# A change to a kernel

A Trainium2 kernel in Tile. Each change is traced through the code before it is run; then its result is given, and at the end why.

## The inputs

From the reference program:

~~~python
D_MODEL = 1024
BATCH = 1
SEQ = 256
DEPTH = 2
CHUNK = 64
Q_BLOCK = 128
EPS = 1e-6
NEG = -1e30
FOX_HEADS = 4
FOX_DIM = 64
DIFF_HEADS = 4
DIFF_QK = 64
DIFF_V = 2 * DIFF_QK
MLA_HEADS = 4
MLA_NOPE = 64
MLA_ROPE = 32
MLA_V = 64
MLA_Q_RANK = 256
MLA_KV_RANK = 128
ROPE_THETA = 10000.0
D_FF = 2816
CONV_W = 3
MIX_WIDTH = FOX_HEADS * FOX_DIM + DIFF_HEADS * DIFF_V + MLA_HEADS * MLA_V
IN_SIZES = (FOX_HEADS * FOX_DIM, FOX_HEADS * FOX_DIM, FOX_HEADS * FOX_DIM, FOX_HEADS,
            DIFF_HEADS * 2 * DIFF_QK, DIFF_HEADS * 2 * DIFF_QK, DIFF_HEADS * DIFF_V,
            MLA_Q_RANK, MLA_KV_RANK, MLA_ROPE)
IN_COLS = sum(IN_SIZES)
RET_HEAD_DIM = 128
RET_WIDTH = D_MODEL // 2
RET_HEADS = RET_WIDTH // RET_HEAD_DIM
HGRN_HEAD_DIM = 128
HGRN_WIDTH = D_MODEL - RET_WIDTH
HGRN_HEADS = HGRN_WIDTH // HGRN_HEAD_DIM
MIX_WIDTH_2 = RET_WIDTH + HGRN_WIDTH
IN_WIDTHS = [RET_WIDTH] * 4 + [HGRN_WIDTH] * 5
IN_COLS_2 = sum(IN_WIDTHS)
RET_CHUNK = 128
HGRN_CHUNK = 64
def setup_inputs(seed=0):
    out = dict(first_inputs(seed))
    for name, value in second_inputs(seed + 1).items():
        if name != "x":
            out[name + "_2"] = value
    return out
def setup_inputs(seed=0):
    import zlib
    import numpy as np
    out = dict(_drawn_inputs(seed))
    spreads = {}
    factors = {'q_norm_g': 8.0,
     'kv_norm_g': 6.026,
     'ret_norm_g_2': 3.542,
     'hgrn_norm_g_2': 3.692,
     'lower_bounds_2': 5.873,
     'norm2_g_2': 2.732,
     'final_norm_g_2': 2.824}
    for name, (base, spread) in spreads.items():
        noise = np.random.default_rng([zlib.crc32(name.encode()), seed]).standard_normal(out[name].shape)
        drawn = base * np.exp(spread * noise) if base else spread * noise
        out[name] = __import__('jax').numpy.asarray(drawn.astype(out[name].dtype))
    for name, factor in factors.items():
        out[name] = (out[name] * factor).astype(out[name].dtype)
    return out
~~~

## The kernel

This version passes the check below. Parts that the changes do not touch are left out, as marked.

~~~python
import math
from contextlib import ExitStack
import numpy as np
import concourse.bass as bass
import concourse.tile as tile
from concourse import mybir
from concourse._compat import with_exitstack
F32 = mybir.dt.float32
F32R = mybir.dt.float32r
U8 = mybir.dt.uint8
AF = mybir.ActivationFunctionType
OP = mybir.AluOpType
AX = mybir.AxisListType
PSUM = bass.MemoryType.PSUM
T = 256
D = 1024
# ... lines 17 to 19 left out
EPS = 1e-6
BIG = 3.0e38
R_LN1, R_LN2, R_DIFF, R_QN, R_KVN = 0, 16, 32, 34, 38
R_N1, R_N2, R_RET, R_HGRN, R_LB = 40, 56, 72, 80, 88
N_ROWS = 96
def host_constants():
# ... lines 26 to 29 left out
    c["ident"] = np.eye(128, dtype=f)
    c["tri"] = np.stack([(p[:, None] + 128 * m <= t[None, :]) for m in range(2)], 1).astype(f)
# ... lines 32 to 51 left out
    lg = np.log1p(-(2.0 ** (-5.0 - np.arange(4))))
    e = np.abs(np.arange(384)[None, :] - 128 - p[:, None])
    c["decay"] = np.stack([np.exp(lg[h] * e) * 128.0 ** -0.5 for h in range(4)], 1).astype(f)
    c["level"] = np.stack([(p[:, None] // (2 * h) == p[None, :] // (2 * h)) & (p[:, None] // h != p[None, :] // h)
                           for h in (1, 2, 4, 8, 16, 32, 64)], 1).astype(f)
    c["iota32"] = np.broadcast_to(np.arange(32, dtype=f), (128, 32))
# ... lines 58 to 77 stand in the diff
    def pool(self, ctx, name, bufs=1, **kw):
        return ctx.enter_context(self.tc.tile_pool(name=name, bufs=bufs, reuse_waits="tile", **kw))
    def nm(self, s):
        self.n += 1
        return f"{s}_{self.n}"
    def til(self, P, shape, tag, bufs=1, dt=F32):
        return P.tile(shape, dt, tag=tag, name=self.nm(tag), bufs=bufs)
    def acc(self):
        return self.pa.tile([128, 512], F32, tag="acc", name=self.nm("acc"))
    def mm(self):
        return self.pm.tile([128, 512], F32, tag="mm", name=self.nm("mm"))
    def small(self, n, tag="sm"):
        return self.S.tile([128, n], F32, tag=f"{tag}{n}", name=self.nm("sm"))
    def col(self, r):
        return self.pc[:, r:r + 1]
    def ring(self, ctx, name, size, **kw):
        self.RAW, self.ring_size, self.ring_next = self.pool(ctx, name, **kw), size, 0
    def raw(self, src, kc, n):
        t = self.RAW.tile([128, kc, n], F32, tag=f"raw{self.ring_next % self.ring_size}", name=self.nm("raw"))
# ... lines 97 to 99 left out
    def split_w(self, src, kc, n):
        nc = self.nc
        raw = self.raw(src, kc, n)
        u = kc // 2
        parts = []
        for i in range(2):
            h = self.W.tile([128, u, n], F32R, tag="w", name=self.nm("wh"))
            l = self.W.tile([128, u, n], F32R, tag="w", name=self.nm("wl"))
            r = raw[:, i * u:i * u + u]
            nc.scalar.copy(h, r)
            nc.vector.tensor_sub(l, r, h.bitcast(F32))
            parts.append((h, l))
        return lambda k: (parts[k // u][0][:, k % u], parts[k // u][1][:, k % u])
    def split_x(self, h, l, src, scale=None):
        nc = self.nc
        if scale is None:
            nc.scalar.copy(h, src)
            nc.vector.tensor_sub(l, src, h.bitcast(F32))
        else:
            nc.scalar.activation(h, src, AF.Copy, scale=scale)
            nc.vector.scalar_tensor_tensor(l, src, scale, h.bitcast(F32), OP.mult, OP.subtract)
    def mm_T(self, out, w, ft, x, kc=8):
        nc = self.nc
        for k in range(kc):
            wh, wl = w(k)
            xh, xl = x(k)
            a, b = wh[:, ft * 128:ft * 128 + 128], wl[:, ft * 128:ft * 128 + 128]
            nc.tensor.matmul(out, lhsT=a, rhs=xh, start=k == 0, stop=False)
            nc.tensor.matmul(out, lhsT=a, rhs=xl, start=False, stop=False)
            nc.tensor.matmul(out, lhsT=b, rhs=xh, start=False, stop=k == kc - 1)
    def mm_tok(self, out, x, m, w, c0, n, start, stop):
        nc = self.nc
        (wh, wl), (xh, xl) = w, x
        a, b = xh[:, m * 128:m * 128 + 128], xl[:, m * 128:m * 128 + 128]
# ... lines 134 to 153 stand in the diff
        return r
    def token_rstd(self, m, junk):
        nc = self.nc
        ss = self.small(2, "ss")
        for n in range(2):
            c = slice(n * 512, n * 512 + 512)
            nc.scalar.activation(junk[:, c], self.x[:, m, c], AF.Square, scale=D ** -0.5, accum_out=ss[:, n:n + 1])
        ms = self.small(1)
        nc.vector.scalar_tensor_tensor(ms, ss[:, 0:1], EPS, ss[:, 1:2], OP.add, OP.add)
        return self.rpow(ms, 1)
    def token_norm(self, P):
        nc = self.nc
        xs = self.til(P, [128, 2, D], "xs")
        for m in range(2):
            r = self.token_rstd(m, xs[:, m])
            for n in range(2):
                c = slice(n * 512, n * 512 + 512)
                nc.vector.tensor_scalar(xs[:, m, c], self.x[:, m, c], r, None, OP.mult)
        return xs
    def transposed(self, xs):
        for kk in range(KD // 2):
            ps = self.mm()
            for m in range(2):
                for j in range(2):
                    k = kk * 2 + j
                    self.nc.tensor.transpose(ps[:, j * T + m * 128:j * T + m * 128 + 128],
                                             xs[:, m, k * 128:k * 128 + 128], self.ident)
            for j in range(2):
                yield kk * 2 + j, ps[:, j * T:j * T + T]
    def norm_T(self, P, row):
        xs = self.token_norm(P)
        xh = self.til(P, [128, KD, T], "xh", dt=F32R)
        xl = self.til(P, [128, KD, T], "xl", dt=F32R)
        for k, ps in self.transposed(xs):
            self.split_x(xh[:, k], xl[:, k], ps, self.col(row + k))
        return lambda k: (xh[:, k], xl[:, k])
    def setup(self):
        nc, a, C = self.nc, self.a, self.C
        self.x = C.tile([128, 2, D], F32, name="x_res")
        for m in range(2):
            nc.sync.dma_start(self.x[:, m], a["x"][0, m * 128:m * 128 + 128, :])
        self.ident = C.tile([128, 128], F32, name="ident")
# ... lines 196 to 212 stand in the diff
        return t
    def setup_a(self, P):
        nc, a = self.nc, self.a
        q = nc.sync
        self.alibi = self.const(P, "alibi", [128, 4, 384])
        self.cmask = self.const(P, "cmask", [128, 384])
        self.rope_a = self.const(P, "rope_a", [128, 2, 2, 64])
        self.tri = self.const(P, "tri", [128, 2, T])
        self.fmask = self.const(P, "fmask", [128, 384])
        lam = P.tile([128, 2, 4, 64], F32, name="lam_in")
        for j, nme in enumerate(("lam_q1", "lam_k1", "lam_q2", "lam_k2")):
            s = a[nme]
            q.dma_start(lam[:, :, j, :], bass.AP(tensor=s.tensor, offset=s.offset, ap=[[0, 128], [64, 2], [1, 64]]))
        fb = a["fgate_b"]
        self.fb = P.tile([128, 2, 4], F32, name="fgate_b")
        q.dma_start(self.fb, bass.AP(tensor=fb.tensor, offset=fb.offset, ap=[[0, 128], [4, 2], [1, 4]]))
        pr = P.tile([128, 2, 2, 64], F32, name="lam_pr")
        lv = lam.rearrange("p l (a b) d -> p l a b d", b=2)
        nc.vector.tensor_tensor(pr, lv[:, :, :, 0, :], lv[:, :, :, 1, :], OP.mult)
        sm = P.tile([128, 4], F32, name="lam_s")
        nc.vector.tensor_reduce(sm, pr.rearrange("p l a d -> p (l a) d"), AX.X, OP.add)
        ex = P.tile([128, 4], F32, name="lam_e")
        nc.scalar.activation(ex, sm, AF.Exp)
        exv = ex.rearrange("p (l a) -> p l a", a=2)
        self.lam = P.tile([128, 2], F32, name="lam")
        nc.vector.tensor_sub(self.lam, exv[:, :, 0], exv[:, :, 1])
        self.dg = P.tile([128, 2], F32, name="diff_g")
        for l in range(2):
            li = 0.8 - 0.6 * math.exp(-0.3 * l)
            nc.vector.tensor_scalar(self.lam[:, l:l + 1], self.lam[:, l:l + 1], li, None, OP.add)
            nc.vector.tensor_scalar(self.dg[:, l:l + 1], self.col(R_DIFF + l), 1.0 - li, None, OP.mult)
    def setup_conv(self, P, A):
        nc, a = self.nc, self.a
# ... lines 246 to 252 stand in the diff
                c = (l * 4 + j) * 44
                nc.tensor.transpose(ps[:, c:c + 44], crow[:, j, :], self.ident[:44, :44])
        nc.vector.tensor_copy(self.cv.rearrange("p a b c -> p (a b c)"), ps[:, :352])
    def softmax(self, A, ps, bias, tag):
# ... lines 257 to 263 stand in the diff
                                           OP.add, OP.min, accum_out=mx[:, m:m + 1])
            nc.scalar.activation(p[:, c:c + n], ns[:, c:c + n], AF.Exp, bias=mx[:, m:m + 1], scale=-1.0,
                                 accum_out=rs[:, m:m + 1])
        return p, rs
    def transpose_p(self, A, p):
        nc = self.nc
        ps = self.mm()
        for b in range(3):
            nc.tensor.transpose(ps[:, b * 128:b * 128 + 128], p[:, b * 128:b * 128 + 128], self.ident)
        pt = self.til(A, [128, 384], "pt", 3)
        nc.scalar.copy(pt, ps[:, :384])
        return pt
    def mixer_a(self, i, A, CA):
        nc, a = self.nc, self.a
        w_in = a["w_in"][i]
        X = self.norm_T(self.X, R_LN1 + i * 8)
        tile_ = lambda shape, tag, bufs=1, dt=F32: self.til(A, shape, tag, bufs, dt)
        QT = ((0, 128), (128, 256))
        o_pairs = {}
        def pair(k0):
# ... lines 284 to 367 stand in the diff
            for h in hs:
                ps = self.mm()
                nc.tensor.matmul(ps[:, 0:128], lhsT=q(h)[:, 0:128], rhs=k(h)[:, 0:128], start=True, stop=True)
                nc.tensor.matmul(ps[:, 128:384], lhsT=q(h)[:, 128:256], rhs=k(h), start=True, stop=True)
                sm.append(self.softmax(A, ps, bias, "0"))
            yield
            pts = []
            for p, rs in sm:
                ri = self.small(2)
                nc.vector.reciprocal(ri, rs)
                for m, (c, n) in enumerate(QT):
                    nc.vector.tensor_scalar(p[:, c:c + n], p[:, c:c + n], ri[:, m:m + 1], None, OP.mult)
                pts.append(self.transpose_p(A, p))
            yield
            po = self.mm()
            for kb in range(2):
                for j, h in enumerate(hs):
# ... lines 385 to 387 left out
            oh, ol = pair(k0)
            self.split_x(oh[:, pr], ol[:, pr], po[:, :T])
        def attend_diff(h):
            P2 = []
            for j in range(2):
                ps = self.mm()
                qT_, kT_ = dq[64 * j:64 * j + 64, h], dk[64 * j:64 * j + 64, h]
                nc.tensor.matmul(ps[:, 0:128], lhsT=qT_[:, 0:128], rhs=kT_[:, 0:128], start=True, stop=True)
                nc.tensor.matmul(ps[:, 128:384], lhsT=qT_[:, 128:256], rhs=kT_, start=True, stop=True)
                P2.append(self.softmax(A, ps, self.alibi[:, h], str(j)))
            yield
            (p1, r1), (p2, r2) = P2
            i1, i2 = self.small(2), self.small(2)
# ... lines 401 to 403 left out
            for m, (c, n) in enumerate(QT):
# ... lines 405 to 407 left out
            pt = self.transpose_p(A, p1)
            yield
            po = self.mm()
            v = lambda m: dv[:, m, h * 128:h * 128 + 128]
# ... lines 412 to 414 left out
            ss = self.small(2, "ss")
            od = tile_([128, 2, 128], "od", 2)
            for m in range(2):
                nc.scalar.activation(od[:, m], po[:, m * 128:m * 128 + 128], AF.Square, scale=128.0 ** -0.5,
                                     accum_out=ss[:, m:m + 1])
            nc.vector.tensor_copy(od.rearrange("p a b -> p (a b)"), po[:, :T])
            ms = self.small(2)
            nc.vector.tensor_scalar(ms, ss, EPS, None, OP.add)
            r = self.rpow(ms, 2)
            yield
            for m in range(2):
                nc.vector.tensor_scalar(od[:, m], od[:, m], r[:, m:m + 1], None, OP.mult)
            ps = self.mm()
            for m in range(2):
                nc.tensor.transpose(ps[:, m * 128:m * 128 + 128], od[:, m], self.ident)
            oh, ol = pair(2 + h // 2 * 2)
            self.split_x(oh[:, h % 2], ol[:, h % 2], ps[:, :T], self.dg[:, i:i + 1])
        mla = lambda pr: attend(6, pr, lambda h: qT[:, h], lambda h: kT[:, h], self.cmask,
# ... lines 433 to 484 stand in the diff
            for k in range(2):
                for m in range(2):
                    for n in range(2):
                        self.mm_tok(acc[m][n], X(k), m, W(k), n * 512, 512, first and k == 0, False)
            return
        for m in range(2):
            for n in range(2):
                for k in range(2):
                    self.mm_tok(acc[m][n], X(k), m, W(k), n * 512, 512, False, k == 1)
                xv = self.x[:, m, n * 512:n * 512 + 512]
                nc.vector.tensor_add(xv, xv, acc[m][n])
    def rope_a_apply(self, A, dst, src, which, m, nh):
        nc = self.nc
        tab = self.rope_a[:, which, m]
        bc = lambda c0, n: tab[:, None, c0:c0 + n].to_broadcast([128, nh, n])
        t = self.til(A, [128, nh, 32], f"rope{nh}", 2)
        nc.vector.tensor_tensor(t[:, :, 0:16], src[:, :, 16:32], bc(32, 16), OP.mult)
        nc.vector.tensor_tensor(t[:, :, 16:32], src[:, :, 0:16], bc(48, 16), OP.mult)
        nc.vector.tensor_tensor(dst, src, bc(0, 32), OP.mult)
        nc.vector.tensor_add(dst, dst, t)
    def ff_a(self, i, A):
        nc, a = self.nc, self.a
        w_up, w_down = a["w_up"][i], a["w_down"][i]
        X = self.norm_T(self.X, R_LN2 + i * 8)
        acc = [[self.acc() for n in range(2)] for m in range(2)]
        NB = DFF // 256
        def up(b):
            ps, y = [], []
            for s in range(2):
                w = self.split_w(w_up[:, s * DFF + b * 256:s * DFF + b * 256 + 256]
                                 .rearrange("(k p) c -> p k c", p=128), 8, 256)
                ps.append(self.mm())
                for j in range(2):
                    self.mm_T(ps[s][:, j * T:j * T + T], w, j, X)
                y.append(self.til(A, [128, 2, T], f"y{s}", 2))
                for j in range(2):
                    ft = s * 22 + b * 2 + j
                    cw = lambda r: self.cv[:, i, r, ft:ft + 1]
# ... lines 523 to 527 left out
            hh = self.til(A, [128, 2, T], "hh", 2, F32R)
# ... lines 529 to 582 left out
    def mixer_b(self, i, A):
        nc, a = self.nc, self.a
        w_in = a["w_in_2"][i]
        X = self.norm_T(self.X, R_N1 + i * 8)
        tile_ = lambda shape, tag, bufs=1, dt=F32: self.til(A, shape, tag, bufs, dt)
# ... lines 588 to 590 left out
        for d, c0 in ((1, 2560), (0, 3072)):
            for half in range(2):
                ps = self.proj_T(w_in, c0 + 256 * half, X)
                hs = slice(2 * half, 2 * half + 2)
                pv = ps.rearrange("p (h t) -> p h t", h=2)
# ... lines 596 to 605 left out
        for half in range(2):
# ... lines 607 to 609 left out
            hs = slice(2 * half, 2 * half + 2)
# ... lines 611 to 656 left out
        for c0, dst in ((0, rq), (512, rk)):
            for half in range(2):
# ... lines 659 to 663 left out
                dv = dst[:, 2 * half:2 * half + 2]
# ... lines 665 to 670 left out
        acc = self.proj_tok(w_in, 1024, 512, X)
        for m in range(2):
            nc.scalar.copy(rv[:, m], acc[m])
        def silu_gate(c0, tag):
            acc = self.proj_tok(w_in, c0, 512, X)
# ... lines 676 to 681 left out
        def pair(k0):
            if k0 not in o_pairs:
                o_pairs[k0] = (self.til(self.X, [128, 2, T], "oh", 3, F32R), self.til(self.X, [128, 2, T], "ol", 3, F32R))
            return o_pairs[k0]
        srg = silu_gate(1536, "srg")
        for h in range(4):
# ... lines 688 to 699 left out
            ss = self.small(2, "ss")
            od = tile_([128, 2, 128], "od", 2)
            for m in range(2):
                nc.scalar.activation(od[:, m], po[:, m * 128:m * 128 + 128], AF.Square, scale=128.0 ** -0.5,
                                     accum_out=ss[:, m:m + 1])
            ms = self.small(2)
            nc.vector.tensor_scalar(ms, ss, EPS, None, OP.add)
            r = self.rpow(ms, 2)
# ... lines 708 to 710 left out
            ps = self.mm()
            for m in range(2):
                nc.tensor.transpose(ps[:, TS[m]], od[:, m], self.ident)
            oh, ol = pair(h // 2 * 2)
            self.split_x(oh[:, h % 2], ol[:, h % 2], ps[:, :T], self.col(R_RET + 4 * i + h))
        hv = tile_([128, 2, 512], "ks")
        acc = self.proj_tok(w_in, 3584, 512, X)
        for m in range(2):
            nc.scalar.copy(hv[:, m], acc[m])
        o = self.til(self.X, [128, 2, 512], "xs")
        rs = []
        for m in range(2):
            ph = self.mm()
# ... lines 724 to 727 left out
            ss = self.small(1, "ss")
            nc.scalar.activation(o[:, m], ph, AF.Square, scale=512.0 ** -0.5, accum_out=ss)
            nc.scalar.copy(o[:, m], ph)
            ms = self.small(1)
            nc.vector.tensor_scalar(ms, ss, EPS, None, OP.add)
            rs.append(self.rpow(ms, 1))
        shg = silu_gate(4096, "q2")
        for m in range(2):
            nc.vector.scalar_tensor_tensor(o[:, m], o[:, m], rs[m], shg[:, m], OP.mult, OP.mult)
        for pr in range(2):
            ps = self.mm()
            oh, ol = pair(4 + 2 * pr)
            for j in range(2):
                for m in range(2):
# ... lines 742 to 748 stand in the diff
        gc = lambda k: self.col(R_N2 + i * 8 + k)
        TS = halves()
        wr = self.wr[:, i]
        xs = self.token_norm(self.X)
        xT = self.til(self.X, [128, KD, T], "xe")
        for k, ps in self.transposed(xs):
            if k % 2:
                nc.scalar.activation(xT[:, k], ps, AF.Copy, scale=gc(k))
            else:
                nc.vector.tensor_scalar(xT[:, k], ps, gc(k), None, OP.mult)
        lp = self.mm()
        for k in range(KD):
            nc.tensor.matmul(lp[0:16, :T], lhsT=wr[:, k], rhs=xT[:, k], start=k == 0, stop=k == KD - 1)
        lT = A.tile([16, T], F32, tag="wk", name=self.nm("lT"))
        nc.vector.tensor_copy(lT, lp[0:16, :T])
        lp = self.mm()
        for m in range(2):
            nc.tensor.transpose(lp[:, m * 16:m * 16 + 16], lT[:, TS[m]], self.ident[:16, :16])
        lv = lp[:, :32].rearrange("p (m e) -> p m e", m=2)
        nmx = self.small(2, "mx")
        nc.vector.tensor_reduce(nmx, lv, AX.X, OP.max, negate=True)
        af = tile_([128, 2, 16], "af")
        rs = self.small(2, "rs")
        for m in range(2):
            nc.scalar.activation(af[:, m], lv[:, m], AF.Exp, bias=nmx[:, m:m + 1], accum_out=rs[:, m:m + 1])
        ri = self.small(2)
        nc.vector.reciprocal(ri, rs)
        nc.vector.tensor_tensor(af, af, ri[:, :, None].to_broadcast([128, 2, 16]), OP.mult)
        ps = self.mm()
        for m in range(2):
            nc.tensor.transpose(ps[0:16, TS[m]], af[:, m], self.ident)
        e16 = lambda tag, n=T: A.tile([16, n], F32, tag=tag, name=self.nm(tag))
# ... lines 781 to 786 left out
        nc.vector.tensor_tensor_scan(cum, sel, sel, 0.0, OP.add, OP.max)
        nc.vector.tensor_mul(cum, cum, sel)
        ps = self.mm()
# ... lines 790 to 793 left out
        oh = self.til(self.X, [128, 2, 16, 32], "onehot", dt=F32R)
# ... lines 795 to 832 left out
        for g in range(4):
            G = [self.acc() for n in range(2)]
            U = [self.acc() for n in range(2)]
            for k in range(KD):
                rows = slice(k * 128, k * 128 + 128)
# ... lines 838 to 866 left out
    def run(self, out):
        nc = self.nc
        self.setup()
        with ExitStack() as sw:
            self.weight_pools(sw, "a")
            with ExitStack() as s:
                CA = self.pool(s, "consts_a")
                for i in range(2):
                    with ExitStack() as s2:
                        A = self.pool(s2, f"mix_a{i}")
                        self.X = self.pool(s2, f"mix_ax{i}")
                        self.mixer_a(i, A, CA)
                    with ExitStack() as s2:
                        A = self.pool(s2, f"ff_a{i}")
                        self.X = self.pool(s2, f"ff_ax{i}")
                        self.ff_a(i, A)
            s = self.ctx
            CB = self.pool(s, "consts_b")
            self.setup_b(CB)
            with ExitStack() as s2:
                self.final_norm(self.pool(s2, "norm_a"), self.a["final_g"])
            self.run_mixer_b(0)
        self.run_experts(0)
        with ExitStack() as sw:
            self.weight_pools(sw, "b")
            self.run_mixer_b(1)
        self.run_experts(1)
        with ExitStack() as s2:
            self.final_norm(self.pool(s2, "norm_b"), self.a["final_norm_g_2"])
        for m in range(2):
            nc.sync.dma_start(out[0, m * 128:m * 128 + 128], self.x[:, m])
    def run_mixer_b(self, i):
        with ExitStack() as s:
            A = self.pool(s, f"mix_b{i}")
            self.X = self.pool(s, f"mix_bx{i}")
            self.mixer_b(i, A)
    def run_experts(self, i):
        with ExitStack() as s:
            self.ring(s, f"raw_e{i}", 15)
            A = self.pool(s, f"exp_{i}")
# ... lines 907 to 932 left out
~~~

## The check

Each version is built for the chip and then run in the instruction-level simulator with its race detector on. The run must end, and the outputs must be finite and agree with the reference within bounds. A version can fail by a data race, a semaphore race, a deadlock, NaN or inf, wrong values, a read of memory that it has not written, or a refusal by the build. The simulator fills memory that was never written with NaN and refuses most reads of bytes that still belong to an earlier tile. Tile gives a tile its slot at its first write; tiles of one tag take their slots in the order in which the code first writes them, while other ready work may be reordered; a deadlock over slots is found when the kernel is built.

## Change 1, to the kernel above

~~~diff
--- before.py
+++ after.py
@@ -58,20 +58,26 @@
     return {k: np.ascontiguousarray(v) for k, v in c.items()}
 def halves(n=2):
     return [(slice(i * 128, i * 128 + 128)) for i in range(n)]
-def pipelined(jobs):
-    active = []
-    jobs = list(jobs)
-    while jobs or active:
-        if jobs:
-            active.append(jobs.pop(0))
-        for j in list(active):
-            if next(j, StopIteration) is StopIteration:
-                active.remove(j)
+def interleave(dense, chain):
+    active, step, ready = [], 0, None
+    chain = list(chain)
+    if dense:
+        ready = dense[0][0]()
+    while step < len(dense) or active or chain:
+        active = [g() for n, g in chain if n == step] + active
+        chain = [(n, g) for n, g in chain if n > step]
+        active = [g for g in active if next(g, StopIteration) is not StopIteration]
+        if step < len(dense):
+            now = ready
+            if step + 1 < len(dense):
+                ready = dense[step + 1][0]()
+            dense[step][1](now)
+        step += 1
 class Net:
     def __init__(self, ctx, tc, a):
         self.ctx, self.tc, self.nc, self.a = ctx, tc, tc.nc, a
         self.C = self.pool(ctx, "consts")
-        self.S = self.pool(ctx, "small", 4)
+        self.S = self.pool(ctx, "small", 8)
         self.pa = self.pool(ctx, "pacc", 4, space=PSUM)
         self.pm = self.pool(ctx, "pmm", 4, space=PSUM)
         self.n = 0
@@ -134,20 +140,35 @@
         nc.tensor.matmul(out, lhsT=a, rhs=wh[:, c0:c0 + n], start=start, stop=False)
         nc.tensor.matmul(out, lhsT=a, rhs=wl[:, c0:c0 + n], start=False, stop=False)
         nc.tensor.matmul(out, lhsT=b, rhs=wh[:, c0:c0 + n], start=False, stop=stop)
+    def item_T(self, w_in, c0, X, done):
+        def run(w):
+            ps = self.acc()
+            for ft in range(2):
+                self.mm_T(ps[:, ft * T:ft * T + T], w, ft, X)
+            done(ps)
+        return [(lambda: self.split_w(w_in[:, c0:c0 + 256].rearrange("(k p) c -> p k c", p=128), 8, 256), run)]
+    def items_tok(self, w_in, c0, n, X, done):
+        acc = []
+        def item(kk):
+            def run(w):
+                if kk == 0:
+                    acc.extend(self.acc() for m in range(2))
+                for k in range(4):
+                    for m in range(2):
+                        self.mm_tok(acc[m][:, :n], X(kk * 4 + k), m, w(k), 0, n, kk + k == 0, kk * 4 + k == 7)
+                if kk == 1:
+                    done(acc)
+            return (lambda: self.split_w(w_in[kk * 512:kk * 512 + 512, c0:c0 + n]
+                                         .rearrange("(k p) c -> p k c", p=128), 4, n), run)
+        return [item(0), item(1)]
     def proj_T(self, w_in, c0, X):
-        w = self.split_w(w_in[:, c0:c0 + 256].rearrange("(k p) c -> p k c", p=128), 8, 256)
-        ps = self.acc()
-        for ft in range(2):
-            self.mm_T(ps[:, ft * T:ft * T + T], w, ft, X)
-        return ps
+        out = []
+        interleave(self.item_T(w_in, c0, X, out.append), [])
+        return out[0]
     def proj_tok(self, w_in, c0, n, X):
-        acc = [self.acc() for m in range(2)]
-        for kk in range(2):
-            w = self.split_w(w_in[kk * 512:kk * 512 + 512, c0:c0 + n].rearrange("(k p) c -> p k c", p=128), 4, n)
-            for k in range(4):
-                for m in range(2):
-                    self.mm_tok(acc[m][:, :n], X(kk * 4 + k), m, w(k), 0, n, kk + k == 0, kk * 4 + k == 7)
-        return acc
+        out = []
+        interleave(self.items_tok(w_in, c0, n, X, out.append), [])
+        return out[0]
     def rpow(self, ms, k):
         r = self.small(k)
         self.nc.gpsimd.tensor_tensor(r, ms, self.mhalf[:, :k], OP.pow)
@@ -196,17 +217,19 @@
         nc.sync.dma_start(self.ident, a["ident"])
         self.mhalf = C.tile([128, 8], F32, name="mhalf")
         nc.vector.memset(self.mhalf, -0.5)
-        rows = C.tile([N_ROWS, 128], F32, name="rows")
-        for j, (nme, r) in enumerate((("ln1_g", R_LN1), ("ln2_g", R_LN2), ("diff_norm_g", R_DIFF),
-                                      ("q_norm_g", R_QN), ("kv_norm_g", R_KVN), ("norm1_g_2", R_N1),
-                                      ("norm2_g_2", R_N2), ("ret_norm_g_2", R_RET), ("hgrn_norm_g_2", R_HGRN),
-                                      ("lower_bounds_2", R_LB))):
-            s = a[nme].rearrange("l (k p) -> (l k) p", p=128)
-            (nc.scalar if j % 2 else nc.sync).dma_start(rows[r:r + s.shape[0]], s)
-        ps = self.mm()
-        nc.tensor.transpose(ps[:, :N_ROWS], rows, self.ident[:N_ROWS, :N_ROWS])
         self.pc = C.tile([128, N_ROWS], F32, name="pcols")
-        nc.vector.tensor_copy(self.pc, ps[:, :N_ROWS])
+        with ExitStack() as st:
+            R = self.pool(st, "rows")
+            rows = R.tile([N_ROWS, 128], F32, name="rows")
+            for j, (nme, r) in enumerate((("ln1_g", R_LN1), ("ln2_g", R_LN2), ("diff_norm_g", R_DIFF),
+                                          ("q_norm_g", R_QN), ("kv_norm_g", R_KVN), ("norm1_g_2", R_N1),
+                                          ("norm2_g_2", R_N2), ("ret_norm_g_2", R_RET), ("hgrn_norm_g_2", R_HGRN),
+                                          ("lower_bounds_2", R_LB))):
+                s = a[nme].rearrange("l (k p) -> (l k) p", p=128)
+                (nc.scalar if j % 2 else nc.sync).dma_start(rows[r:r + s.shape[0]], s)
+            ps = self.mm()
+            nc.tensor.transpose(ps[:, :N_ROWS], rows, self.ident[:N_ROWS, :N_ROWS])
+            nc.vector.tensor_copy(self.pc, ps[:, :N_ROWS])
     def const(self, P, name, shape, dt=F32):
         t = P.tile(shape, dt, name=f"c_{name}")
         self.nc.sync.dma_start(t, self.a[name])
@@ -246,7 +269,7 @@
         self.cv = P.tile([128, 2, 4, 44], F32, name="conv_cols")
         ps = self.mm()
         for l in range(2):
-            crow = A.tile([44, 4, 128], F32, tag="qs", name=self.nm("crow"))
+            crow = self.X.tile([44, 4, 128], F32, tag="xs", name=self.nm("crow"))
             nc.gpsimd.dma_start(crow[:, 0:3, :], a["conv_w"][l].rearrange("w (t p) -> t w p", p=128))
             nc.gpsimd.dma_start(crow[:, 3, :], a["conv_b"][l].rearrange("(t p) -> t p", p=128))
             for j in range(4):
@@ -257,7 +280,7 @@
         nc = self.nc
         ns = self.til(A, [128, 384], "ns", 3)
         mx = self.small(2, "mx")
-        p = self.til(A, [128, 384], "p" + tag, 3)
+        p = self.til(A, [128, 384], "p" + tag, 4 if tag == "0" else 3)
         rs = self.small(2, "rs")
         for m, (c, n) in enumerate(((0, 128), (128, 256))):
             nc.vector.tensor_tensor_reduce(ns[:, c:c + n], ps[:, c:c + n], bias[:, c:c + n], -1.0, BIG,
@@ -284,84 +307,121 @@
             if k0 not in o_pairs:
                 o_pairs[k0] = (self.til(self.X, [128, 2, T], "oh", 3, F32R), self.til(self.X, [128, 2, T], "ol", 3, F32R))
             return o_pairs[k0]
-        acc = self.proj_tok(w_in, 2308, 416, X)
         wq = tile_([128, 2, 384], "wq")
         nc.sync.dma_start(wq, a["w_uq"][i].rearrange("(k p) c -> p k c", p=128))
         wkv = tile_([128, 4, 2, 64], "wkv")
         nc.sync.dma_start(wkv, a["w_ukv"][i].rearrange("p (h a d) -> p h a d", h=4, a=2))
-        if i == 0:
-            self.setup_a(CA)
         cq, ckv = tile_([128, 2, 256], "cq"), tile_([128, 2, 128], "ckv")
         kr = tile_([128, 2, 96], "kr")
-        nc.gpsimd.memset(kr, 0.0)
-        ss = self.small(4, "ss")
-        for m in range(2):
-            nc.scalar.activation(cq[:, m], acc[m][:, 0:256], AF.Square, scale=1.0 / 16, accum_out=ss[:, m:m + 1])
-            nc.scalar.activation(ckv[:, m], acc[m][:, 256:384], AF.Square, scale=128.0 ** -0.5,
-                                 accum_out=ss[:, 2 + m:3 + m])
-        ms = self.small(4)
-        nc.vector.tensor_scalar(ms, ss, EPS, None, OP.add)
-        r4 = self.rpow(ms, 4)
-        for m in range(2):
-            nc.scalar.activation(cq[:, m], acc[m][:, 0:256], AF.Copy, scale=r4[:, m:m + 1])
-            nc.scalar.activation(ckv[:, m], acc[m][:, 256:384], AF.Copy, scale=r4[:, 2 + m:3 + m])
-            self.rope_a_apply(A, kr[:, m, None, 64:96], acc[m][:, None, 384:416], 0, m, 1)
         cqT, ckvT = tile_([128, 2, T], "cqT"), tile_([128, T], "ckvT")
-        ps = self.mm()
-        for k in range(2):
-            for m in range(2):
-                c = k * T + m * 128
-                nc.tensor.transpose(ps[:, c:c + 128], cq[:, m, k * 128:k * 128 + 128], self.ident)
-            nc.scalar.activation(cqT[:, k], ps[:, k * T:k * T + T], AF.Copy, scale=self.col(R_QN + 2 * i + k))
-        ps = self.mm()
-        for m in range(2):
-            nc.tensor.transpose(ps[:, m * 128:m * 128 + 128], ckv[:, m], self.ident)
-            nc.tensor.transpose(ps[0:96, T + m * 128:T + m * 128 + 128], kr[:, m], self.ident)
-        nc.scalar.activation(ckvT, ps[:, :T], AF.Copy, scale=self.col(R_KVN + i))
         kT = A.tile([96, 4, T], F32, tag="kT", name=self.nm("kT"))
-        nc.scalar.copy(kT[64:96], ps[64:96, None, T:2 * T].to_broadcast([32, 4, T]))
-        for hh in range(2):
-            ps = self.mm()
-            for j in range(2):
-                nc.tensor.matmul(ps[0:64, j * T:j * T + T], lhsT=wkv[:, 2 * hh + j, 0, :], rhs=ckvT, start=True,
-                                 stop=True)
-            nc.scalar.copy(kT[0:64, 2 * hh:2 * hh + 2].rearrange("p a b -> p (a b)"), ps[0:64])
-        vm = tile_([128, 2, 256], "vm")
-        ps = self.mm()
-        for m in range(2):
-            nc.tensor.matmul(ps[:, m * 256:m * 256 + 256], lhsT=ckvT[:, m * 128:m * 128 + 128], rhs=wkv[:, :, 1, :],
-                             start=True, stop=True)
-        nc.vector.tensor_copy(vm.rearrange("p a b -> p (a b)"), ps)
-        qs = tile_([128, 2, 4, 96], "qs")
-        for m in range(2):
+        qT = A.tile([96, 4, T], F32, tag="qT", name=self.nm("qT"))
+        vm, qs = tile_([128, 2, 256], "vm"), tile_([128, 2, 4, 96], "qs")
+        def latent_in(acc):
+            if i == 0:
+                self.setup_a(CA)
+            nc.gpsimd.memset(kr, 0.0)
+            ss = self.small(4, "ss")
+            for m in range(2):
+                nc.scalar.activation(cq[:, m], acc[m][:, 0:256], AF.Square, scale=1.0 / 16, accum_out=ss[:, m:m + 1])
+                nc.scalar.activation(ckv[:, m], acc[m][:, 256:384], AF.Square, scale=128.0 ** -0.5,
+                                     accum_out=ss[:, 2 + m:3 + m])
+            ms = self.small(4)
+            nc.vector.tensor_scalar(ms, ss, EPS, None, OP.add)
+            r4 = self.rpow(ms, 4)
+            for m in range(2):
+                nc.scalar.activation(cq[:, m], acc[m][:, 0:256], AF.Copy, scale=r4[:, m:m + 1])
+                nc.scalar.activation(ckv[:, m], acc[m][:, 256:384], AF.Copy, scale=r4[:, 2 + m:3 + m])
+                self.rope_a_apply(A, kr[:, m, None, 64:96], acc[m][:, None, 384:416], 0, m, 1)
+        def latent():
             ps = self.mm()
             for k in range(2):
-                nc.tensor.matmul(ps[:, :384], lhsT=cqT[:, k, m * 128:m * 128 + 128], rhs=wq[:, k], start=k == 0,
-                                 stop=k == 1)
-            pv = ps[:, :384].rearrange("p (h d) -> p h d", h=4)
-            nc.scalar.activation(qs[:, m, :, 0:64], pv[:, :, 0:64], AF.Copy, scale=96.0 ** -0.5)
-            self.rope_a_apply(A, qs[:, m, :, 64:96], pv[:, :, 64:96], 1, m, 4)
-        qT = A.tile([96, 4, T], F32, tag="qT", name=self.nm("qT"))
-        for hh in range(2):
-            ps = self.mm()
-            for j in range(2):
                 for m in range(2):
-                    c = (j * 2 + m) * 128
-                    nc.tensor.transpose(ps[0:96, c:c + 128], qs[:, m, 2 * hh + j], self.ident)
-            nc.vector.tensor_copy(qT[:, 2 * hh:2 * hh + 2].rearrange("p a b -> p (a b)"), ps[0:96])
+                    c = k * T + m * 128
+                    nc.tensor.transpose(ps[:, c:c + 128], cq[:, m, k * 128:k * 128 + 128], self.ident)
+                nc.scalar.activation(cqT[:, k], ps[:, k * T:k * T + T], AF.Copy, scale=self.col(R_QN + 2 * i + k))
+            ps = self.mm()
+            for m in range(2):
+                nc.tensor.transpose(ps[:, m * 128:m * 128 + 128], ckv[:, m], self.ident)
+                nc.tensor.transpose(ps[0:96, T + m * 128:T + m * 128 + 128], kr[:, m], self.ident)
+            nc.scalar.activation(ckvT, ps[:, :T], AF.Copy, scale=self.col(R_KVN + i))
+            nc.scalar.copy(kT[64:96], ps[64:96, None, T:2 * T].to_broadcast([32, 4, T]))
+            yield
+            for m in range(2):
+                ps = self.mm()
+                for k in range(2):
+                    nc.tensor.matmul(ps[:, :384], lhsT=cqT[:, k, m * 128:m * 128 + 128], rhs=wq[:, k], start=k == 0,
+                                     stop=k == 1)
+                pv = ps[:, :384].rearrange("p (h d) -> p h d", h=4)
+                nc.scalar.activation(qs[:, m, :, 0:64], pv[:, :, 0:64], AF.Copy, scale=96.0 ** -0.5)
+                self.rope_a_apply(A, qs[:, m, :, 64:96], pv[:, :, 64:96], 1, m, 4)
+            for hh in range(2):
+                ps = self.mm()
+                for j in range(2):
+                    nc.tensor.matmul(ps[0:64, j * T:j * T + T], lhsT=wkv[:, 2 * hh + j, 0, :], rhs=ckvT, start=True,
+                                     stop=True)
+                nc.scalar.copy(kT[0:64, 2 * hh:2 * hh + 2].rearrange("p a b -> p (a b)"), ps[0:64])
+            yield
+            for hh in range(2):
+                ps = self.mm()
+                for j in range(2):
+                    for m in range(2):
+                        c = (j * 2 + m) * 128
+                        nc.tensor.transpose(ps[0:96, c:c + 128], qs[:, m, 2 * hh + j], self.ident)
+                nc.vector.tensor_copy(qT[:, 2 * hh:2 * hh + 2].rearrange("p a b -> p (a b)"), ps[0:96])
+            ps = self.mm()
+            for m in range(2):
+                nc.tensor.matmul(ps[:, m * 256:m * 256 + 256], lhsT=ckvT[:, m * 128:m * 128 + 128],
+                                 rhs=wkv[:, :, 1, :], start=True, stop=True)
+            nc.vector.tensor_copy(vm.rearrange("p a b -> p (a b)"), ps)
         dq, dk = tile_([128, 4, T], "dq"), tile_([128, 4, T], "dk")
         dv = tile_([128, 2, 512], "dv")
-        for half in range(2):
-            hs = slice(2 * half, 2 * half + 2)
-            ps = self.proj_T(w_in, 772 + 256 * half, X)
-            nc.scalar.activation(dq[:, hs].rearrange("p a b -> p (a b)"), ps, AF.Copy, scale=0.125)
-            ps = self.proj_T(w_in, 1284 + 256 * half, X)
-            nc.scalar.copy(dk[:, hs].rearrange("p a b -> p (a b)"), ps)
-        acc = self.proj_tok(w_in, 1796, 512, X)
-        for m in range(2):
-            nc.scalar.copy(dv[:, m], acc[m])
-        if i == 0:
-            self.setup_conv(CA, A)
+        def to_sb(dst, scale):
+            return lambda ps: nc.scalar.activation(dst.rearrange("p a b -> p (a b)"), ps, AF.Copy, scale=scale)
+        def dv_in(acc):
+            for m in range(2):
+                nc.scalar.copy(dv[:, m], acc[m])
+            if i == 0:
+                self.setup_conv(CA, A)
+        fv = tile_([128, 2, 260], "fv")
+        fq, fk = tile_([128, 4, T], "fq"), tile_([128, 4, T], "fk")
+        nlf = tile_([128, 2, 4], "nlf")
+        def fv_in(acc):
+            for m in range(2):
+                nc.vector.tensor_copy(fv[:, m], acc[m][:, :260])
+        def fqk_in(dst, scale):
+            def done(ps):
+                for ft in range(2):
+                    for j in range(2):
+                        b = slice(64 * j, 64 * j + 64)
+                        nc.scalar.activation(dst[b, 2 * ft + j], ps[b, ft * T:ft * T + T], AF.Copy, scale=scale)
+            return done
+        def gates():
+            z, e = tile_([128, 2, 4], "z"), tile_([128, 2, 4], "e")
+            nc.vector.tensor_tensor(z, fv[:, :, 256:260], self.fb[:, None, i, :].to_broadcast([128, 2, 4]), OP.add)
+            nc.scalar.activation(e, z, AF.Abs)
+            nc.scalar.activation(e, e, AF.Exp, scale=-1.0)
+            nc.scalar.activation(e, e, AF.Ln, bias=1.0)
+            nc.vector.tensor_scalar(z, z, 0.0, None, OP.min)
+            nc.vector.tensor_sub(nlf, e, z)
+            wc = self.til(self.X, [128, 2, 4, 128], "xs")
+            nc.gpsimd.memset(wc, 0.0)
+            for s in range(2):
+                for pr in range(2):
+                    for j in range(2):
+                        base, b = 64 * (1 - j), s * 2 + pr
+                        nc.gpsimd.tensor_copy(wc[:, :, b, base + s], nlf[:, :, 2 * pr + j])
+                        nc.gpsimd.memset(wc[0:1, 0, b, base + 1 - s:base + 2 - s], -1.0 if s == 0 else 1.0)
+            yield
+            for s, dst in ((0, fk), (1, fq)):
+                for pr in range(2):
+                    ps = self.mm()
+                    for m in range(2):
+                        nc.tensor.matmul(ps[:, :T], lhsT=wc[:, m, s * 2 + pr], rhs=self.tri[:, m], start=m == 0,
+                                         stop=m == 1)
+                    for j in range(2):
+                        b = slice(64 * (1 - j), 64 * (1 - j) + 64)
+                        nc.vector.tensor_copy(dst[b, 2 * pr + j], ps[b, :T])
         def attend(k0, pr, q, k, bias, v):
             hs = (2 * pr, 2 * pr + 1)
             sm = []
@@ -433,52 +493,27 @@
                                 lambda m, h: vm[:, m, h * 64:h * 64 + 64])
         fox = lambda pr: attend(0, pr, lambda h: fq[:, h], lambda h: fk[:, h], self.fmask,
                                 lambda m, h: fv[:, m, h * 64:h * 64 + 64])
-        pipelined([mla(0), mla(1)] + [attend_diff(h) for h in range(4)])
-        fv = tile_([128, 2, 260], "fv")
-        acc = self.proj_tok(w_in, 512, 260, X)
-        for m in range(2):
-            nc.scalar.copy(fv[:, m], acc[m][:, :260])
-        fq, fk = tile_([128, 4, T], "fq"), tile_([128, 4, T], "fk")
-        for c0, sc, dst in ((0, 0.125, fq), (256, 1.0, fk)):
-            ps = self.proj_T(w_in, c0, X)
-            for ft in range(2):
-                for j in range(2):
-                    b = slice(64 * j, 64 * j + 64)
-                    nc.scalar.activation(dst[b, 2 * ft + j], ps[b, ft * T:ft * T + T], AF.Copy, scale=sc)
-        z, e, nlf = tile_([128, 2, 4], "z"), tile_([128, 2, 4], "e"), tile_([128, 2, 4], "nlf")
-        nc.vector.tensor_tensor(z, fv[:, :, 256:260], self.fb[:, None, i, :].to_broadcast([128, 2, 4]), OP.add)
-        nc.scalar.activation(e, z, AF.Abs)
-        nc.scalar.activation(e, e, AF.Exp, scale=-1.0)
-        nc.scalar.activation(e, e, AF.Ln, bias=1.0)
-        nc.vector.tensor_scalar(z, z, 0.0, None, OP.min)
-        nc.vector.tensor_sub(nlf, e, z)
-        wc = tile_([128, 2, 4, 128], "wc")
-        nc.gpsimd.memset(wc, 0.0)
-        for s, qk in ((0, "k"), (1, "q")):
-            for pr in range(2):
-                for j in range(2):
-                    base = 64 * (1 - j)
-                    h = 2 * pr + j
-                    b = s * 2 + pr
-                    nc.gpsimd.tensor_copy(wc[:, :, b, base + s], nlf[:, :, h])
-                    nc.gpsimd.memset(wc[0:1, 0, b, base + 1 - s:base + 2 - s], -1.0 if s == 0 else 1.0)
-        for s, dst in ((0, fk), (1, fq)):
-            for pr in range(2):
-                ps = self.mm()
-                for m in range(2):
-                    nc.tensor.matmul(ps[:, :T], lhsT=wc[:, m, s * 2 + pr], rhs=self.tri[:, m], start=m == 0,
-                                     stop=m == 1)
-                for j in range(2):
-                    b = slice(64 * (1 - j), 64 * (1 - j) + 64)
-                    nc.vector.tensor_copy(dst[b, 2 * pr + j], ps[b, :T])
-        pipelined([fox(0), fox(1)])
-        self.out_proj(a["w_o"][i], pair, (6, 2, 4, 0))
-    def out_proj(self, w, pair, order):
-        acc = [[self.acc() for n in range(2)] for m in range(2)]
-        for j, k0 in enumerate(order):
-            ws = self.split_w(w[k0 * 128:k0 * 128 + 256, :].rearrange("(k p) c -> p k c", p=128), 2, D)
-            oh, ol = pair(k0)
-            self.tok_block(acc, lambda k: (oh[:, k], ol[:, k]), ws, j == 0, j == len(order) - 1)
+        dense = self.items_tok(w_in, 2308, 416, X, latent_in) + self.items_tok(w_in, 1796, 512, X, dv_in)
+        for half in range(2):
+            hs = slice(2 * half, 2 * half + 2)
+            dense += self.item_T(w_in, 772 + 256 * half, X, to_sb(dq[:, hs], 0.125))
+            dense += self.item_T(w_in, 1284 + 256 * half, X, to_sb(dk[:, hs], 1.0))
+        dense += self.items_tok(w_in, 512, 260, X, fv_in)
+        dense += self.item_T(w_in, 0, X, fqk_in(fq, 0.125)) + self.item_T(w_in, 256, X, fqk_in(fk, 1.0))
+        dense += self.items_out(a["w_o"][i], pair, (6, 2, 4, 0))
+        interleave(dense, [(2, latent)] + [(6 + pr, lambda pr=pr: mla(pr)) for pr in range(2)] +
+                   [(7 + h, lambda h=h: attend_diff(h)) for h in range(4)] + [(10, gates)] +
+                   [(12 + pr, lambda pr=pr: fox(pr)) for pr in range(2)])
+    def items_out(self, w, pair, order):
+        acc = []
+        def item(j, k0):
+            def run(ws):
+                if j == 0:
+                    acc.extend([self.acc() for n in range(2)] for m in range(2))
+                oh, ol = pair(k0)
+                self.tok_block(acc, lambda k: (oh[:, k], ol[:, k]), ws, j == 0, j == len(order) - 1)
+            return (lambda: self.split_w(w[k0 * 128:k0 * 128 + 256, :].rearrange("(k p) c -> p k c", p=128), 2, D), run)
+        return [item(j, k0) for j, k0 in enumerate(order)]
     def tok_block(self, acc, X, W, first, last):
         nc = self.nc
         if not last:
@@ -742,7 +777,7 @@
                     nc.tensor.transpose(ps[:, j * T + m * 128:j * T + m * 128 + 128],
                                         o[:, m, (2 * pr + j) * 128:(2 * pr + j) * 128 + 128], self.ident)
                 self.split_x(oh[:, j], ol[:, j], ps[:, j * T:j * T + T], self.col(R_HGRN + 4 * i + 2 * pr + j))
-        self.out_proj(a["w_out_2"][i], pair, (0, 2, 4, 6))
+        interleave(self.items_out(a["w_out_2"][i], pair, (0, 2, 4, 6)), [])
     def experts(self, i, A):
         nc, a = self.nc, self.a
         tile_ = lambda shape, tag, bufs=1, dt=F32: self.til(A, shape, tag, bufs, dt)
~~~

### Trace

**Step 1. The diff in order.**
- `pipelined` becomes `interleave(dense, chain)`: one prepared weight item ahead, with generators advanced before each dense item. It touches the code order of tags "w", raw, "acc", "mm".
- Pool `small` goes from 4 to 8 slots per tag.
- `item_T` and `items_tok` are new; `proj_T` and `proj_tok` wrap them.
- `rows` moves into a short-lived pool; `pcols` stays in `consts`.
- `crow` moves from A's tag "qs" to `self.X`'s tag "xs".
- Tag "p0" goes from 3 slots to 4; "p1" stays at 3.
- `mixer_a` is cut into `latent_in`, `latent`, `dv_in`, `fv_in`, `fqk_in`, `gates`; `wc` takes tag "xs"; the `fv` copy moves to VectorE.
- `out_proj` becomes `items_out`, also called from `mixer_b`.

**Step 2. The schedule by hand.** The dense indices are 0,1 latent; 2,3 dv; 4 dq half 0; 5 dk half 0; 6 dq half 1; 7 dk half 1; 8,9 fv; 10 fq; 11 fk; 12 to 15 output. At each step the generators advance first, new ones in front, then `ready = dense[step + 1][0]()`, then `dense[step][1](now)`.
- Step 0: no generators; weights of 1 prepared; item 0 creates two accs.
- Step 7: order mla(1), diff(0), mla(0).
- Step 15: fox(1) finishes, then item 15 runs; `step + 1 < len(dense)` is false, so nothing is prepared.

The loop ends with `active` empty: diff(3) runs 10 to 13, fox(1) 13 to 15.

**Step 3. Is every tile written in the code before its first reader?**
- `latent` starts at 2; `latent_in` ran as `done(acc)` of item 1. It first calls `self.setup_a(CA)`, so `self.rope_a` exists before `rope_a_apply`.
- `latent` has two yields: steps 2, 3, 4. It writes `ckvT` and the rope rows of `kT` at 2, `qs` and the rest of `kT` at 3, `qT` and `vm` at 4. mla(0) reads them from 6.
- diff(0) starts at 7 and reads head 0 of `dq`, `dk`, written at 4 and 5. diff(2) at 9 needs half 1, written at 6 and 7. `dv` is written at 3.
- `gates` at 10 reads `fv[:, :, 256:260]`; `fv_in` ran at the end of 9.
- fox(0) at 12 reads `fq`, `fk`. `fqk_in` fills rows `64*j` onward at 10 and 11; `gates` fills rows `64*(1-j)` onward at 11. Together they cover 128 partitions of every head. At 11 the `gates` half of `fk` precedes the projection half, but the row sets are disjoint, so nothing is overwritten.

**Step 4. Do the output items read finished pairs?** The order is `(6, 2, 4, 0)`. mla's third segments fall at 8 and 9; item 12 reads pair 6. diff has three yields, so diff(h) ends at 10+h: pair 2 is complete at 11 for item 13, and pair 4 at 13 for item 14. fox ends at 14 and 15, and the generator precedes `dense[15][1]`. Tag "oh" has 3 slots for four pairs: pair 0 is first written at 14, after item 12, the last reader of pair 6, in the code. The shapes match: `acc.extend([self.acc() ...] for m ...)` appends two lists of two, which `tok_block` indexes as `acc[m][n]`.

**Step 5. Can tag "p0" with 4 slots deadlock?** Step 6: mla(0) takes two. Step 7: mla(1) takes two, then diff(0) wants a fifth, in the code before mla(0)'s second segment releases any. So diff(0)'s first Exp waits for mla(0)'s first transpose. What does that transpose need?
- `ri`, tag "sm2": no blocked first write lies ahead of it.
- An "mm" bank: ahead come mla(1)'s two and diff(0)'s two. Those four are released by `tensor_tensor_reduce`, which needs "ns" and "mx2", not "p0".
- "ns" has 3 slots: mla(1)'s two Exps use p0 slots 3 and 4 and free theirs; diff(0)'s two score tiles then fit even while both wait.
- "rs2": diff(0) j=1 waits behind j=0, as first writes keep order; mla(0) has its own already. Six are outstanding against 8.
- "pt": mla(0)'s two are the first.

So mla(0) proceeds, since other ready work may be reordered, and p0 slot 1 comes free. The over-count is a stall, with no cycle.

**Step 6. Can "pt" (3 slots) deadlock through "mm"?** Step 8 order: diff(1) seg 1, mla(1) seg 2, diff(0) seg 2, mla(0) seg 3. mla(0) holds two pts. mla(1)'s first takes the third; its second and diff(0)'s wait, each holding one "mm" bank because `nc.scalar.copy(pt, ...)` has not run. mla(0)'s `po = self.mm()` is the next "mm" tile and makes three of 4 banks. It reads pts 1 and 2, already written, and releases both. Step 9: diff(1)'s pt may wait with one bank held, and mla(1)'s `po` takes another. Step 14: fox(1)'s second pt waits with one bank, and fox(0)'s `po` frees two. Each wait resolves from work that is ready.

**Step 7. Other tags.**
- "p1": at most two live, at 8 to 10. p0 from step 8 on: mla(1) 2, diff(0) 1, diff(1) 1, exactly four.
- "od", 2 slots: at 10, diff(1)'s new one beside diff(0)'s.
- "sm2": `r` crosses one yield; with `ri`, `i1`, `i2` and `ms` short-lived, 8 suffice.
- "acc": `items_tok` holds two through two consecutive dense items and no chain uses `acc`; item 12's four wait only for `done` copies of items before it.
- "w": two items hold eight tiles in code order. The count is in a left-out line; if it is smaller, the next item's copies wait for this item's matmuls, which need no later "w" tile.

**Step 8. Tag "xs".** The sequence is the norm's `xs`, crow 0, crow 1, `wc`. `transposed` consumes the first inside `norm_T`; X's lambda returns only `xh` and `xl`. crow 1 waits for crow 0's transposes into `ps`, which take no further tile. `wc` is 4096 bytes per partition against 8192 for `xs`, and is fully cleared by `nc.gpsimd.memset(wc, 0.0)`. `crow` is written whole by its two DMAs before it is read. `setup_conv` runs inside `dv_in` with `self.X` the mix_ax0 pool, and `self.cv` exists before `ff_a`.

**Step 9. `rows`.** Its pool closes after the copy to `self.pc`. Later pools may take its bytes, but Tile orders the reuse behind its readers. Rows 0 to 95 are all loaded, as the ten ranges abut.

**Step 10. Operands and space.** The VectorE `fv` copy reads fp32 PSUM into fp32 SBUF, which the Trainium skill's PSUM page allows; GpSimd touches no PSUM (it works on `kr`, `wc` and `nlf`, among others). In mix_a, `wc` gives back 4096 bytes and p0 adds 1536; the small tiles grow slightly and `rows` returns 512. The total cannot be formed.

**Step 11. Closures and the second mixer.** `lambda pr=pr` and `lambda h=h` bind per trip, and `item(kk)` and `item(j, k0)` bind by argument. `self.cmask` and `self.fmask` are read when the lambdas are called, at 6 and 12, after `setup_a`. In `proj_tok`, `out[0]` is the two-acc list; in `proj_T` it is the bank. `mixer_b` writes all its pairs before `items_out`.

**Step 12. Weighing.** No fault was found. The riskiest access is diff(0)'s fifth p0 tile at step 7 in front of mla(0)'s release; it is closed by `pts.append(self.transpose_p(A, p))`, which can run without that tile. What remains is the hidden slot counts and the space total. The forecast is a pass.

Verdict before the run: it passes the check (chance of passing: 85 in 100).

### Result

The version passed the check.

## Why change 1 passed

A near version deadlocked:

~~~text
DeadlockException: Deadlock detected!
Tile crow_76_429 (needed by I-430, InstDMACopy from kernel.py::271) is waiting for a slot of tag 'qs' of pool 'mix_a0' (bufs=1); all of that tag's slots are held by qs_25_173.
Tile raw_344_1717 (needed by I-1718, InstDMACopy from kernel.py::104) is waiting for a slot of tag 'raw2' of pool 'raw_a' (bufs=1); all of that tag's slots are held by raw_291_1378.
Tile raw_351_1783 (needed by I-1784, InstDMACopy from kernel.py::104) is waiting for a slot of tag 'raw3' of pool 'raw_a' (bufs=1); all of that tag's slots are held by raw_305_1441.
[cut]
~~~

From that version to this one (the hunks that bear on the fault; 2 others are left out):

~~~diff
--- before.py
+++ after.py
@@ -268,5 +270,5 @@
         ps = self.mm()
         for l in range(2):
-            crow = A.tile([44, 4, 128], F32, tag="qs", name=self.nm("crow"))
+            crow = self.X.tile([44, 4, 128], F32, tag="xs", name=self.nm("crow"))
             nc.gpsimd.dma_start(crow[:, 0:3, :], a["conv_w"][l].rearrange("w (t p) -> t w p", p=128))
             nc.gpsimd.dma_start(crow[:, 3, :], a["conv_b"][l].rearrange("(t p) -> t p", p=128))
~~~

The place most exposed is `setup_conv`, now called inside `dv_in`, that is at item 3 while the generator of `latent` is in flight. In the near version `crow` was the tile of tag 'qs' of A, one slot. `qs` is written by `latent` at step 3, before `dv_in` in the code, and its last readers are the transposes of `latent`'s third segment at step 4. So crow stands behind `qs_25_173`, exactly as the message says. The printed part of the message does not spell out the rest of the cycle, but the code gives it. The "mm" tile of `setup_conv` is first written by crow's transpose, and the "mm" tiles of `latent`'s third segment, which the transposes that would free `qs` write, come after it in the code; tiles of one tag are first written in code order. The raw2 and raw3 tiles that the message also shows waiting are created later, and those transposes need neither.

In this version `crow = self.X.tile([44, 4, 128], F32, tag="xs", ...)` stands behind the norm's `xs`, whose readers all lie in `norm_T`, before any chain. `wc` comes later, at step 10. The wait therefore needs nothing of `latent`'s third segment.

In the kernel before the change the 'qs' tag was safe: `qT` was filled from `qs` before `self.setup_conv(CA, A)` was reached in the code.

The two other hunks between the near version and this one are not shown; the printed part of the message names only the tags 'qs', 'raw2' and 'raw3'.

On a chip. No chip run of this version is shown, and a pass in the simulator leaves that open.

The trace in hindsight. The forecast was right. Step 8 decides it: the norm's `xs` is finished inside `norm_T`, so crow waits on nothing in `latent`'s third segment. It does not name the old 'qs' conflict, and step 12 ranks the fifth p0 tile as the riskiest, while the near run broke at crow.

Step 7's p0 count of four holds at step 8 in code order: mla(0)'s two are last read by its transposes of step 7, which precede diff(1)'s tile. It leaves out the fox tiles of steps 12 and 13, which reach four again at step 13 and never more. Step 7's "w" count and step 10's space rest on left-out lines; the pass settles both.

To carry over. When work is reordered so that a helper runs amid half-finished generators, check each single-slot tag the helper borrows: the holder's last reader must come before the borrower in the code, or need nothing that waits behind the borrower.
